# A change to a kernel

A Trainium2 kernel in Tile. Each change is traced through the code before it is run; then its result is given, and at the end why.

## The inputs

From the reference program:

~~~python
D_MODEL = 1024
BATCH = 1
SEQ = 256
DEPTH = 1
MIX_WIDTH = D_MODEL
SGU_GROUPS = 4
SGU_CH = D_MODEL // 8
SGU_WIDTH = SGU_GROUPS * SGU_CH
CHUNK = 128
DIFF_HEADS = 4
DIFF_QK_DIM = D_MODEL // 16
DIFF_V_DIM = 2 * DIFF_QK_DIM
DIFF_QK_WIDTH = DIFF_HEADS * 2 * DIFF_QK_DIM
DIFF_WIDTH = DIFF_HEADS * DIFF_V_DIM
Q_BLOCK = 128
IN_WIDTH = 2 * SGU_WIDTH + 2 * DIFF_QK_WIDTH + DIFF_WIDTH
MEM_LEN = 256
MEM_HEADS = 4
MEM_HEAD_DIM = D_MODEL // MEM_HEADS
MEM_WIDTH = MEM_HEADS * MEM_HEAD_DIM
N_GROUPS = 4
EXPERTS_PER_GROUP = 8
N_EXPERTS = N_GROUPS * EXPERTS_PER_GROUP
TOP_K = 2
D_EXPERT = D_MODEL // 2
EXPERT_BLOCK = 128
RMS_EPS = 1e-6
LN_EPS = 1e-5
N_MIXERS = 2
ATT_HEADS = 8
ATT_HEAD_DIM = D_MODEL // ATT_HEADS
MOBA_BLOCK = 256
MOBA_TOPK = 3
MOBA_QUERY_CHUNK = 32
MLSTM_HEADS = 8
MLSTM_DV = D_MODEL // MLSTM_HEADS
MLSTM_DQK = MLSTM_DV // 2
MLSTM_CHUNK = 64
GATE_SOFTCAP = 15.0
D_FF = 4 * D_MODEL
N_ATTN_LAYERS = (DEPTH + N_MIXERS - 1) // N_MIXERS
def setup_inputs(seed=0):
    out = dict(first_inputs(seed))
    for name, value in second_inputs(seed + 1).items():
        if name != "x":
            out[name + "_2"] = value
    return out
def setup_inputs(seed=0):
    import zlib
    import numpy as np
    out = dict(_drawn_inputs(seed))
    spreads = {}
    factors = {'sgu_ln_b': 3.914,
     'lambda_k1': 4.558,
     'lambda_q2': 4.616,
     'norm_xq': 2.844,
     'norm_mem': 3.618,
     'b_router_group': 50.016,
     'b_router_expert': 30.916,
     'norm_ffn': 3.055}
    for name, (base, spread) in spreads.items():
        noise = np.random.default_rng([zlib.crc32(name.encode()), seed]).standard_normal(out[name].shape)
        drawn = base * np.exp(spread * noise) if base else spread * noise
        out[name] = __import__('jax').numpy.asarray(drawn.astype(out[name].dtype))
    for name, factor in factors.items():
        out[name] = (out[name] * factor).astype(out[name].dtype)
    return out
~~~

## The kernel

This version passes the check below. Parts that the changes do not touch are left out, as marked.

~~~python
from contextlib import ExitStack
import concourse.bass as bass
import concourse.tile as tile
from concourse import mybir
from concourse._compat import with_exitstack
from concourse.bass import ds
F32 = mybir.dt.float32
F32R = mybir.dt.float32r
BF = mybir.dt.bfloat16
I32 = mybir.dt.int32
U32 = mybir.dt.uint32
AF = mybir.ActivationFunctionType
OP = mybir.AluOpType
AX = mybir.AxisListType
NEG = -1.0e30
RMS_EPS = 1e-6
LN_EPS = 1e-5
MAGIC = float(0x5F3759DF)
LAMBDA_INIT = 0.8 - 0.6
CAP = 64
NE = 32
STRIDE = 256
RAW = 6
RAW2 = 2
SPL = 6
POOLQ = (1,)
S0, S1, S2, S3 = 2, 3, 3, 4
UNITS = (0, 1, 4, 5, 6, 7, 2, 3)
class K:
    def __init__(self, tc, I, out):
        self.tc = tc
        self.nc = tc.nc
        self.I = I
        self.out = out
        self.raw2 = None
        self.turn = 0
    def raw_tile(self):
        t = self.turn % (RAW + RAW2)
        self.turn += 1
        pool = self.raw if self.raw2 is None or t < RAW else self.raw2
        return pool.tile([128, 2048], F32, name="raw")
def bcast_rows(ap, n):
    return bass.AP(tensor=ap.tensor, offset=ap.offset, ap=[[0, 128], [1, n]])
C1, C2, C3, C4 = -0.49999818, 0.37500049, -0.31400037, 0.27413783
def rsqrt(k, v, n, scale=None):
    nc = k.nc
    seed = small(k, n, "rqi", dt=I32)
# ... lines 48 to 76 left out
class Chunk:
    def __init__(self, k, src, split=True):
        self.k = k
        a, n = src.shape[1:]
        self.raw, self.his, self.parts = [], [], []
        for h in range(2):
            raw = k.raw_tile()
            k.nc.sync.dma_start(raw.rearrange("p (a n) -> p a n", n=n), src[:, h * a // 2:(h + 1) * a // 2])
            self.raw.append(raw)
        if split:
            self.split()
    def quarter(self, i):
        return self.raw[i // 2][:, (i % 2) * 1024:(i % 2) * 1024 + 1024]
    def high(self):
        hi = self.k.whi.tile([128, 1024], F32R, name="whi")
        self.k.nc.scalar.activation(hi, self.quarter(len(self.his)), AF.Copy)
        self.his.append(hi)
        return len(self.his) == 4
    def low(self, eng=None):
        k, i = self.k, len(self.parts)
        lo = k.wlo.tile([128, 1024], F32R, name="wlo")
        eng = eng or (k.nc.gpsimd if i in POOLQ else k.nc.vector)
        eng.tensor_tensor(lo, self.quarter(i), self.his[i].bitcast(F32), op=OP.subtract)
        self.parts.append((self.his[i], lo))
        return i == 3
    def split(self):
        while not (self.high(), self.low())[1]:
            pass
        return self
    def unit(self, u):
        hi, lo = self.parts[u // 2]
        s = slice((u % 2) * 512, (u % 2) * 512 + 512)
        return hi[:, s], lo[:, s]
def cols(w, c0):
    return w[:, c0:c0 + 512].rearrange("(kt p) n -> p kt n", p=128)
def rows(w, r0):
    return w[r0:r0 + 512, :].rearrange("(ft p) n -> p ft n", p=128)
def tok(tb):
    return slice(tb * 128, tb * 128 + 128)
def half(n):
    return slice(n * 512, n * 512 + 512)
def mm3(nc, out, lhs, rhs, start, stop):
    (lh, ll), (rh, rl) = lhs, rhs
    nc.tensor.matmul(out, lh, rh, start=start, stop=False, skip_group_check=True)
    nc.tensor.matmul(out, lh, rl, start=False, stop=False, skip_group_check=True)
    nc.tensor.matmul(out, ll, rh, start=False, stop=stop, skip_group_check=True)
def token_major(k, xT, chunk, in_turn=False):
    xh, xl = xT
    ps = [k.acc.tile([128, 512], F32, name="acc") for _ in range(2)]
    order = [(kt, tb) for kt in UNITS for tb in range(2)]
    if in_turn:
        order.sort(key=lambda o: o[1])
    for kt, tb in order:
        t = tok(tb)
        mm3(k.nc, ps[tb], (xh[:, kt, t], xl[:, kt, t]), chunk.unit(kt), kt == UNITS[0], kt == UNITS[-1])
    return ps
def feature_major(k, xT, chunk, pool):
    xh, xl = xT
    for pair in range(2):
        ps = pool.tile([128, 2, 256], F32, name="acc" if pool is k.acc else "wk")
        for r in range(2):
            f = tok(2 * pair + r)
            for kt in UNITS:
                wh, wl = chunk.unit(kt)
                mm3(k.nc, ps[:, r], (wh[:, f], wl[:, f]), (xh[:, kt], xl[:, kt]),
                    kt == UNITS[0], kt == UNITS[-1])
        yield pair, ps
def load_gain(k, name):
    gb = k.pa.tile([128, 1024], F32, name="gb", bufs=2)
    src = k.I[name]
    k.nc.gpsimd.dma_start(gb, bcast_rows(src, 1024))
    return gb
def small(k, n, name, bufs=4, dt=F32):
    return k.sm.tile([128, n], dt, name=name if n <= 2 else name + "8", bufs=bufs if n <= 2 else 2)
def mean_sq(k, src, junk=None):
    m = small(k, 1, "ms", 8)
    if junk is None:
        junk = k.wk.tile([128, 512], F32, name="wk")
    k.nc.scalar.activation(junk, src, AF.Square, scale=1.0 / 32, accum_out=m)
    return m
def rms(k, parts):
    v = small(k, 1, "rv")
    if len(parts) == 1:
        k.nc.vector.tensor_scalar(v, parts[0], RMS_EPS, None, op0=OP.add)
    else:
        k.nc.vector.tensor_scalar(v, parts[0], parts[1], RMS_EPS, op0=OP.add, op1=OP.add)
    return rsqrt(k, v, 1)
def diagonal(k, r):
    diag = k.pa.tile([128, 128], F32, name="diag", bufs=2)
    k.nc.vector.tensor_scalar(diag, k.ident, r, None, op0=OP.mult)
    return diag
def split_T(k, y, xT, tb, r=None, halves=(0, 1)):
    nc = k.nc
    xh, xl = xT
    diag = k.ident if r is None else diagonal(k, r)
    for q in halves:
        ps = k.wk.tile([128, 4, 128], F32, name="wk")
        for j in range(4):
            nc.tensor.matmul(ps[:, j], y[:, tok(4 * q + j)], diag, start=True, stop=True)
        d = (slice(None), slice(4 * q, 4 * q + 4), tok(tb))
        nc.scalar.activation(xh[d], ps, AF.Copy)
        nc.vector.tensor_sub(xl[d], ps, xh[d].bitcast(F32))
def new_T(k):
    xh = k.pa.tile([128, 8, 256], F32R, name="hTh", bufs=2)
    xl = k.pa.tile([128, 8, 256], F32R, name="hTl", bufs=2)
    return xh, xl
def project_add(k, xT, w, gb, perm=False):
    nc, x = k.nc, k.x
    y = k.pa.tile([128, 2, 1024], F32, name="big8", bufs=1)
# ... lines 186 to 188 left out
        for tb, ps in enumerate(token_major(k, xT, c, in_turn=(n == 1))):
# ... lines 190 to 199 left out
def setup(k, const):
    nc, I = k.nc, k.I
    x = const.tile([128, 2, 1024], F32, name="x")
    for tb in range(2):
        nc.sync.dma_start(x[:, tb], I["x"][0, tok(tb), :])
    k.x = x
    ident = const.tile([128, 128], F32, name="ident")
    nc.gpsimd.memset(ident, 1.0)
    nc.gpsimd.affine_select(ident, ident, pattern=[[-1, 128]], compare_op=OP.is_equal, fill=0.0,
                            base=0, channel_multiplier=1)
    k.ident = ident
    di = k.pa.tile([128, 384], I32, name="gb", bufs=2)
    nc.gpsimd.iota(di[:, 0:128], pattern=[[1, 128]], base=0, channel_multiplier=-1)
    nc.gpsimd.iota(di[:, 128:384], pattern=[[1, 256]], base=-128, channel_multiplier=-1)
    dn = const.tile([128, 384], F32, name="dn")
    nc.vector.tensor_copy(dn, di)
    for c0 in (0, 256):
# ... lines 217 to 219 left out
def softmax_parts(k, s, n, p):
    nc = k.nc
    nm = small(k, n, "nm")
    nc.vector.tensor_reduce(nm, s, axis=AX.X, op=OP.max, negate=True)
    sm = small(k, n, "sme")
    for i in range(n):
        nc.scalar.activation(p[:, i], s[:, i], AF.Exp, bias=nm[:, i:i + 1],
                             accum_out=sm[:, i:i + 1])
    rs = small(k, n, "rs")
    nc.vector.reciprocal(rs, sm)
    return rs
def first_mixers(k):
    nc, tc, I = k.nc, k.tc, k.I
    x = k.x
    with ExitStack() as ctx:
        pb = ctx.enter_context(tc.tile_pool(name="pb", bufs=1))
        def a4(shape):
            return pb.tile(shape, F32, name="a4", bufs=7)
        def t2(shape):
            return pb.tile(shape, F32, name="t2", bufs=5)
        wi = I["w_in"][0]
        hT = new_T(k)
        y = k.pa.tile([128, 2, 1024], F32, name="big8", bufs=1)
        gmix = k.pa.tile([128, 1024], F32, name="gb", bufs=2)
        nc.sync.dma_start(gmix, bcast_rows(I["norm_mix"], 1024))
        for tb in range(2):
# ... lines 246 to 250 left out
        for tb, ps in enumerate(token_major(k, hT, c)):
# ... lines 252 to 254 left out
        for j, ps in feature_major(k, hT, c, k.acc):
            nc.scalar.activation(qT[:, 2 * j:2 * j + 2], ps, AF.Copy, scale=64 ** -0.5)
        gmem = k.pa.tile([128, 1024], F32, name="gb", bufs=2)
        nc.sync.dma_start(gmem, bcast_rows(I["norm_mem"], 1024))
        mem = k.pa.tile([128, 2, 1024], F32, name="big8", bufs=1)
# ... lines 260 to 263 left out
        subln = pb.tile([128, 1], F32, name="subln")
        nc.sync.dma_start(subln, I["diff_subln"].rearrange("o p -> p o"))
        lng = pb.tile([128, 512], F32, name="lng")
        nc.sync.dma_start(lng, bcast_rows(I["sgu_ln_g"], 512))
        lnb = pb.tile([128, 512], F32, name="lnb")
        nc.sync.dma_start(lnb, bcast_rows(I["sgu_ln_b"], 512))
        bs = pb.tile([128, 512], F32, name="bs")
# ... lines 271 to 275 left out
        for j, ps in feature_major(k, hT, c, k.acc):
# ... lines 277 to 279 left out
        ls = pb.tile([128, 2], F32, name="ls")
        nc.vector.tensor_reduce(ls, lt, axis=AX.X, op=OP.add)
        le = pb.tile([128, 2], F32, name="le")
        nc.scalar.activation(le, ls, AF.Exp)
        lam = pb.tile([128, 1], F32, name="lam")
# ... lines 285 to 288 left out
        for tb in range(2):
# ... lines 290 to 293 left out
        S = {}
        def diff_scores(h):
            s = pb.tile([128, 2, 384], F32, name="t3", bufs=2)
            S[h] = s
            for m in range(2):
                r = slice(m * 64, m * 64 + 64)
                sp = k.wk.tile([128, 384], F32, name="wk")
# ... lines 301 to 313 left out
        def diff_values(h):
            if not po:
                po.extend(k.acc.tile([128, 4, 128], F32, name="acc") for _ in range(2))
            p = S[h][:, 0]
            pt = k.wk.tile([128, 384], F32, name="wk")
# ... lines 319 to 329 left out
        for tb, ps in enumerate(token_major(k, hT, c)):
            nc.scalar.activation(val[:, tb], ps, AF.Copy)
        st = t2([128, 8, 6])
        mv = pb.tile([128, 8, 2], F32, name="mv")
# ... lines 334 to 344 left out
        for tb in range(2):
# ... lines 346 to 350 left out
        for j, ps in feature_major(k, hT, c, k.acc):
# ... lines 352 to 358 left out
        def mem_k(n):
            c = Chunk(k, cols(wkv, n * 512))
            t = a4([128, 4, 256])
            kmT.append(t)
            for j, ps in feature_major(k, mT, c, k.acc):
                nc.scalar.activation(t[:, 2 * j:2 * j + 2], ps, AF.Copy)
                yield
        for j, _ in enumerate(mem_k(0)):
            diff_values(2 + j)
        mh, ml = new_T(k)
        os, oss = [], pb.tile([128, 2, 4], F32, name="oss")
# ... lines 370 to 380 left out
        pw = k.wk.tile([128, 512], F32, name="wk")
# ... lines 382 to 385 left out
        for tb in range(2):
            t = tok(tb)
            sp = k.wk.tile([128, 4, 128], F32, name="wk")
# ... lines 389 to 395 left out
        for _ in mem_k(1):
            pass
        for qb in range(2):
            o = os[qb]
            nc.vector.tensor_mul(o, o, ro[:, qb * 4:qb * 4 + 4, None].to_broadcast([128, 4, 128]))
            pt = k.wk.tile([128, 4, 128], F32, name="wk")
# ... lines 402 to 407 left out
        def mem_v(n):
            c = Chunk(k, cols(wkv, 1024 + n * 512))
            t = a4([128, 2, 512])
            vm.append(t)
            for tb, ps in enumerate(token_major(k, mT, c)):
                nc.scalar.activation(t[:, tb], ps, AF.Copy)
        def mem_q(n, hq):
            c = Chunk(k, cols(I["w_q_mem"][0], n * 512))
            t = a4([128, 4, 256])
            qm.append(t)
            for j, ps in feature_major(k, hq, c, k.acc):
                nc.scalar.activation(t[:, 2 * j:2 * j + 2], ps, AF.Copy, scale=256 ** -0.5)
        y, parts = project_add(k, (mh, ml), I["w_out"][0], gxq)
        hq = new_T(k)
        for tb in range(2):
# ... lines 423 to 425 left out
        PR = {}
        def scores(h):
            for qb in range(2):
                sp = k.wk.tile([128, 1, 256], F32, name="wk")
                for d in range(2):
                    f = 2 * h + d
                    nc.tensor.matmul(sp[:, 0], qm[f // 4][:, f % 4, tok(qb)], kmT[f // 4][:, f % 4],
                                     start=(d == 0), stop=(d == 1))
                p = t2([128, 1, 256])
                rs = softmax_parts(k, sp, 1, p)
                nc.vector.tensor_scalar(p[:, 0], p[:, 0], rs, None, op0=OP.mult)
                PR[h, qb] = p
        oT = []
        def attend(h):
# ... lines 440 to 443 left out
            for qb in range(2):
                pt = k.wk.tile([128, 2, 128], F32, name="wk")
# ... lines 446 to 448 left out
            po = k.wk.tile([128, 2, 256], F32, name="wk")
# ... lines 450 to 467 left out
def route_tables(k, R):
    nc, I = k.nc, k.I
    mp = rp = R.mp
    wr = rp.tile([128, 8, 36], F32, name="wr")
    nc.gpsimd.dma_start(wr[:, :, 0:4], I["w_router_group"][0].rearrange("(kt p) n -> p kt n", p=128))
    nc.gpsimd.dma_start(wr[:, :, 4:36], I["w_router_expert"][0].rearrange("(kt p) n -> p kt n", p=128))
    gc = rp.tile([128, 8], F32, name="gc")
    nc.gpsimd.dma_start(gc, I["norm_ffn"].rearrange("o (kt p) -> p (o kt)", p=128))
    rb = rp.tile([128, 36], F32, name="rb")
    nc.gpsimd.dma_start(rb[:, 0:4], bcast_rows(I["b_router_group"], 4))
    nc.gpsimd.dma_start(rb[:, 4:36], bcast_rows(I["b_router_expert"], 32))
    ii = rp.tile([128, 2, 64], I32, name="ii")
    nc.gpsimd.iota(ii, pattern=[[STRIDE, 2], [1, 64]], base=0, channel_multiplier=0)
    R.iof = iof = mp.tile([128, 128], F32, name="iof")
    nc.vector.tensor_copy(iof, ii.rearrange("p a b -> p (a b)"))
    im = rp.tile([128, 2, 64], I32, name="ii")
    nc.gpsimd.iota(im, pattern=[[0, 2], [1, 64]], base=0, channel_multiplier=0)
    imod = rp.tile([128, 128], F32, name="imod")
    nc.vector.tensor_copy(imod, im.rearrange("p a b -> p (a b)"))
    ri = rp.tile([128, NE], I32, name="ri")
    nc.gpsimd.iota(ri[0:64], pattern=[[STRIDE, NE]], base=0, channel_multiplier=1)
    nc.gpsimd.iota(ri[64:128], pattern=[[STRIDE, NE]], base=0, channel_multiplier=1)
    R.rowid = rowid = mp.tile([128, NE], F32, name="rowid")
    nc.vector.tensor_copy(rowid, ri)
    gi = rp.tile([128, 16], I32, name="gi")
    nc.gpsimd.iota(gi, pattern=[[2 * STRIDE, 16]], base=0, channel_multiplier=0)
    gbase = rp.tile([128, 16], F32, name="gbase")
    nc.vector.tensor_copy(gbase, gi)
    R.fold = fold = mp.tile([128, 64], F32, name="fold")
    nc.vector.tensor_copy(fold[0:64], k.ident[0:64, 0:64])
    nc.vector.tensor_copy(fold[64:128], k.ident[64:128, 64:128])
    tri = rp.tile([128, 128], BF, name="tri")
# ... lines 500 to 502 left out
    ones = rp.tile([128, 128], BF, name="ones")
    nc.gpsimd.memset(ones, 1.0)
    R.tables = imod, gbase, tri, ones, wr, rb, gc
class Router:
    def __init__(self, k, R):
        self.k, self.R = k, R
        rp = R.mp
        self.hT = k.pa.tile([128, 8, 256], F32, name="hTl", bufs=2)
        self.gp = rp.tile([128, 2, 8], F32, name="gp")
        k.nc.vector.memset(self.gp, NEG)
        self.lg = rp.tile([128, 2, NE], F32, name="lg")
        self.g8 = rp.tile([128, 2, 8], F32, name="g8")
        self.gi8 = rp.tile([128, 2, 8], U32, name="gi8")
        self.e8 = rp.tile([128, 2, 8], F32, name="e8")
        self.oh = rp.tile([128, 2, 2, NE], F32, name="oh")
        self.pos = rp.tile([128, 2, 2], F32, name="pos")
        self.lp = [k.wk.tile([128, 36], F32, name="wk") for _ in range(2)]
    def gains(self):
        wr, rb, gc = self.R.tables[4:]
        self.k.nc.vector.tensor_mul(wr, wr, gc[:, :, None].to_broadcast([128, 8, 36]))
    def transposed(self, tb, n, copy):
        nc = self.k.nc
        ps = self.k.wk.tile([128, 4, 128], F32, name="wk")
        for j in range(4):
            nc.tensor.transpose(ps[:, j], self.k.x[:, tb, tok(4 * n + j)], self.k.ident)
        out = self.hT[:, 4 * n:4 * n + 4, tok(tb)]
        if copy is nc.scalar:
            copy.activation(out, ps, AF.Copy)
        else:
            copy.tensor_copy(out, ps)
    def logits(self, tb, n):
        wr = self.R.tables[4]
        for kt in range(4 * n, 4 * n + 4):
            self.k.nc.tensor.matmul(self.lp[tb], self.hT[:, kt, tok(tb)], wr[:, kt],
                                    start=(kt == 0), stop=(kt == 7))
    def groups(self, tb, r):
        nc, lp, rb, gp = self.k.nc, self.lp[tb], self.R.tables[5], self.gp
        nc.vector.scalar_tensor_tensor(gp[:, tb, 0:4], lp[:, 0:4], r, rb[:, 0:4],
                                       op0=OP.mult, op1=OP.add)
        nc.vector.scalar_tensor_tensor(self.lg[:, tb], lp[:, 4:36], r, rb[:, 4:36],
                                       op0=OP.mult, op1=OP.add)
        nc.vector.max(self.g8[:, tb], gp[:, tb])
        nc.vector.max_index(self.gi8[:, tb], self.g8[:, tb], gp[:, tb])
    def experts(self):
        nc, R, rp, oh = self.k.nc, self.R, self.R.mp, self.oh
        g1 = rp.tile([128, 2, 4], F32, name="g1")
        ep = rp.tile([128, 2, 4, 8], F32, name="ep")
        el = rp.tile([128, 2, 8], F32, name="el")
        ei = rp.tile([128, 2, 8], U32, name="ei")
        self.eid = eid = rp.tile([128, 2, 2], F32, name="eid")
# ... lines 553 to 559 left out
        for tb in range(2):
# ... lines 561 to 568 left out
        self.M = M = rp.tile([128, 2, NE], BF, name="M")
        nc.vector.tensor_add(M, oh[:, :, 0], oh[:, :, 1])
    def counts(self):
        nc, M = self.k.nc, self.M
        tri, ones = self.R.tables[2:4]
        self.pp = pp = self.k.wk.tile([128, 2, NE], F32, name="wk")
        nc.tensor.matmul(pp[:, 0], tri, M[:, 0], start=True, stop=True)
        nc.tensor.matmul(pp[:, 1], ones, M[:, 0], start=True, stop=False)
        nc.tensor.matmul(pp[:, 1], tri, M[:, 1], start=False, stop=True)
    def slots(self):
        nc, R = self.k.nc, self.R
        op = R.mp.tile([128, 4, NE], F32, name="op")
        R.sid = R.mp.tile([128, 2, 2], F32, name="sid")
        for i in range(4):
            tb, kk = divmod(i, 2)
            nc.vector.scalar_tensor_tensor(op[:, i], self.oh[:, tb, kk], 1.0, self.pp[:, tb], op0=OP.mult,
                                           op1=OP.mult, accum_out=self.pos[:, tb, kk:kk + 1])
        nc.vector.scalar_tensor_tensor(R.sid, self.eid, float(STRIDE), self.pos, op0=OP.mult, op1=OP.add)
    def slots_by_group(self):
        nc, R, gbase = self.k.nc, self.R, self.R.tables[1]
        for tb in range(2):
            nc.vector.tensor_tensor(R.sidm[:, tb], R.sid[:, tb, :, None].to_broadcast([128, 2, 16]),
                                    gbase[:, None, :].to_broadcast([128, 2, 16]), op=OP.subtract)
    def exps(self):
        nc, rp, gp, e8 = self.k.nc, self.R.mp, self.gp, self.e8
        gn = rp.tile([128, 2], F32, name="gn")
        nc.vector.tensor_scalar(gn, self.g8[:, :, 0], -1.0, None, op0=OP.mult)
        d = rp.tile([128, 2], F32, name="d")
        nc.vector.tensor_sub(d, e8[:, :, 1], e8[:, :, 0])
        ge = rp.tile([128, 2, 4], F32, name="ge")
        self.gs = gs = rp.tile([128, 2], F32, name="gs")
        for tb in range(2):
            nc.scalar.activation(ge[:, tb], gp[:, tb, 0:4], AF.Exp, bias=gn[:, tb:tb + 1],
                                 accum_out=gs[:, tb:tb + 1])
        self.ed = rp.tile([128, 2], F32, name="ed")
        nc.scalar.activation(self.ed, d, AF.Exp)
    def weights(self):
        nc, R, rp = self.k.nc, self.R, self.R.mp
        imod = R.tables[0]
        den = rp.tile([128, 2], F32, name="den")
        nc.vector.scalar_tensor_tensor(den, self.ed, 1.0, self.gs, op0=OP.add, op1=OP.mult)
        self.w = w = rp.tile([128, 2, 2], F32, name="w")
        nc.vector.reciprocal(w[:, :, 0], den)
        nc.vector.tensor_mul(w[:, :, 1], w[:, :, 0], self.ed)
        self.po = rp.tile([128, 4, 128], F32, name="usb", bufs=2)
# ... lines 614 to 616 left out
        self.wf = rp.tile([128, 4, NE], F32, name="wf")
        nc.vector.tensor_mul(self.wf, self.oh.rearrange("p t k e -> p (t k) e"),
                             w.rearrange("p t k -> p (t k)")[:, :, None].to_broadcast([128, 4, NE]))
    def row_weights(self):
        k, nc, R = self.k, self.k.nc, self.R
        pw = k.wk.tile([128, NE], F32, name="wk")
        for i in range(4):
            nc.tensor.matmul(pw, self.po[:, i], self.wf[:, i], start=(i == 0), stop=(i == 3))
        nc.vector.tensor_copy(R.wc, pw)
    def rows(self):
        k, nc, R = self.k, self.k.nc, self.R
        ps = k.wk.tile([128, 2, 256], F32, name="wk")
        for kk in range(2):
            for tb in range(2):
                nc.tensor.transpose(ps[:, kk, tok(tb)], R.sid[:, tb, kk:kk + 1].to_broadcast([128, 128]),
                                    k.ident)
        nc.vector.tensor_copy(R.P, ps)
    def overflow(self):
        k, nc, R, rp, oh = self.k, self.k.nc, self.R, self.R.mp, self.oh
        ov = rp.tile([128, 2, 2], F32, name="ov")
        nc.vector.tensor_scalar(ov, self.pos, float(CAP), None, op0=OP.is_ge)
        wo = rp.tile([128, 2, 2], F32, name="wo")
        nc.vector.tensor_mul(wo, self.w, ov)
        for tb in range(2):
            nc.vector.tensor_scalar(R.wov[:, tb], oh[:, tb, 0], wo[:, tb, 0:1], None, op0=OP.mult)
            nc.vector.scalar_tensor_tensor(R.wov[:, tb], oh[:, tb, 1], wo[:, tb, 1:2], R.wov[:, tb],
                                           op0=OP.mult, op1=OP.add)
        self.ovs = rp.tile([128, 1], F32, name="ovs")
        nc.vector.tensor_reduce(self.ovs, ov, axis=AX.XY, op=OP.add)
    def flag(self):
        k, nc, R = self.k, self.k.nc, self.R
        pf = k.wk.tile([1, 128], F32, name="wk")
        nc.tensor.transpose(pf, self.ovs, k.ident)
        ff = R.mp.tile([1, 1], F32, name="ff")
        nc.vector.tensor_reduce(ff, pf, axis=AX.X, op=OP.add)
        nc.vector.tensor_copy(R.flag, ff)
class Routing:
    pass
def moe(k, oT):
    nc, tc, I = k.nc, k.tc, k.I
    x = k.x
    wg, wu, wd = I["w_gate"][0], I["w_up"][0], I["w_down"][0]
    R = Routing()
    with ExitStack() as ctx:
        R.mp = mp = ctx.enter_context(tc.tile_pool(name="moe", bufs=1))
        R.rp = mp
        R.P = mp.tile([128, 2, 256], F32, name="P")
        R.sidm = mp.tile([128, 2, 2, 16], F32, name="sidm")
        R.wc = mp.tile([128, NE], F32, name="wc")
        R.wov = mp.tile([128, 2, NE], F32, name="wov")
        R.flag = mp.tile([1, 1], I32, name="flag")
        k.raw2 = R.raw2 = ctx.enter_context(tc.tile_pool(name="raw2", bufs=RAW2))
        k.turn = 0
        route_tables(k, R)
        gain = load_gain(k, "norm_ffn")
# ... lines 672 to 674 left out
        for tb, ps in enumerate(token_major(k, oT, c)):
            xs = x[:, tb, 0:512]
            nc.vector.tensor_add(xs, xs, ps)
            parts[tb].append(mean_sq(k, xs, mp.tile([128, 512], F32, name="usb", bufs=2)))
        last = Chunk(k, cols(w_o, 512))
        def load(e, kind):
            if kind < 2:
                src = (wg, wu)[kind][e].rearrange("(p kt) n -> p kt n", p=128)
            else:
                src = wd[e].rearrange("(p ft) n -> p ft n", p=128)
            return Chunk(k, src, split=False)
# ... lines 686 to 689 left out
        def load_ahead():
            while order and len(loaded) < (RAW + RAW2) // 2:
                c = order.pop(0)
                chunks[c] = load(*c)
                loaded.append(chunks[c])
        def his(n):
            for _ in range(n):
                load_ahead()
                if loaded:
                    lows.append(loaded[0])
                    if loaded[0].high():
                        loaded.pop(0)
        def los(n, eng=None):
            for c in lows[:n]:
                c.low(eng)
            del lows[:n]
        def split(n):
            for _ in range(n):
                his(1)
                los(1)
        XG = {}
        def one_hots(g):
            D = mp.tile([128, 2, 128], F32, name="D", bufs=2)
            for tb in range(2):
                s0, s1 = (R.sidm[:, tb, i, g:g + 1] if g else R.sid[:, tb, i:i + 1] for i in range(2))
                d0 = mp.tile([128, 128], F32, name="d0", bufs=2)
# ... lines 716 to 718 left out
                else:
                    d1 = mp.tile([128, 128], F32, name="d1", bufs=1)
# ... lines 721 to 723 left out
            xg = k.pa.tile([128, 2, 8, 2, 64], F32R, name="hTh", bufs=2)
            XG[g] = xg, D
        def gather(g, q):
            xg, D = XG[g]
            ps = k.wk.tile([128, 4, 128], F32, name="wk")
            for j in range(4):
                for tb in range(2):
                    nc.tensor.matmul(ps[:, j], R.h[:, tb, tok(4 * q + j)], D[:, tb],
                                     start=(tb == 0), stop=(tb == 1))
            src = ps.rearrange("p kt (e s) -> p e kt s", e=2)
            hi, lo = (xg[:, :, 4 * q:4 * q + 4, i] for i in range(2))
            nc.scalar.activation(hi, src, AF.Copy)
            nc.vector.tensor_sub(lo, src, hi.bitcast(F32))
        def gu(e, chunk, units=UNITS):
            ps = k.wk.tile([128, 512], F32, name="wk")
            xg = XG[e // 2][0]
            for kt in units:
                st = xg[:, e % 2, kt].rearrange("p h s -> p (h s)")
                for i, w in enumerate(chunk.unit(kt)):
                    nc.tensor.matmul(ps, st, w, start=(kt == units[0] and i == 0),
                                     stop=(kt == units[-1] and i == 1))
            return ps
        def scatter(e, dt, yh, yl):
            for tb in range(2):
                for n in range(2):
                    for i, y in enumerate((yh, yl)):
                        nc.tensor.matmul(macc[tb][n], dt[:, tok(tb)], y[:, half(n)], start=False,
                                         stop=(e == NE - 1 and i == 1), skip_group_check=True)
        gsb = {}
        def gate(e, n=0):
            ps = gu(e, chunks.pop((e, 0)), UNITS if e else range(8))
            split(n)
            g = mp.tile([128, 512], F32, name="gsb", bufs=2)
            nc.scalar.activation(g, ps, AF.Copy)
            gsb[e] = g
        q = Router(k, R)
        y = R.h = k.pa.tile([128, 2, 1024], F32, name="big8", bufs=1)
        acc = [k.acc.tile([128, 512], F32, name="acc") for _ in range(2)]
        def project(tb, units):
            xh, xl = oT
            for kt in units:
                mm3(nc, acc[tb], (xh[:, kt, tok(tb)], xl[:, kt, tok(tb)]), last.unit(kt),
                    kt == UNITS[0], kt == UNITS[-1])
        def add(tb):
            xs = x[:, tb, 512:1024]
            nc.vector.tensor_add(xs, xs, acc[tb])
            parts[tb].append(mean_sq(k, xs, mp.tile([128, 512], F32, name="usb", bufs=2)))
        def gained(tb, n):
            out = y[:, tb].rearrange("t (kt p) -> t p kt", kt=8)[:, n * 64:n * 64 + 64]
            xs, gs = (v[:, half(n)].rearrange("t (p kt) -> t p kt", kt=8) for v in (x[:, tb], gain))
            nc.gpsimd.tensor_tensor(out, xs, gs, op=OP.mult)
        def init(tb):
            for n in range(2):
                macc[tb].append(k.acc.tile([128, 512], F32, name="acc"))
                nc.tensor.matmul(macc[tb][n], k.ident, x[:, tb, half(n)], start=True, stop=False,
                                 skip_group_check=True)
        order_of = {nc.tensor.engine, nc.scalar.engine, nc.vector.engine, nc.gpsimd.engine}
        macc = [[], []]
# ... lines 782 to 831 left out
        pend = None
        with tc.manual_schedule(engines=order_of):
            for e in range(NE):
                ps = gu(e, chunks.pop((e, 1)))
                u = mp.tile([128, 512], F32, name="usb", bufs=2)
# ... lines 837 to 849 left out
                pt = k.wk.tile([128, 2, 4, 64], F32, name="wk")
                for i, t in enumerate((gsb[e], u)):
                    for f in range(4):
                        nc.tensor.matmul(pt[:, i, f], t[:, f:512:4], R.fold, start=True, stop=True)
                if e == NE - 1:
                    scatter(*pend)
                sg = mp.tile([128, 4, 64], F32, name="sg", bufs=2)
                nc.scalar.activation(sg, pt[:, 0], AF.Silu)
                a = mp.tile([128, 4, 64], F32, name="a", bufs=2)
                nc.vector.tensor_mul(a, sg, pt[:, 1])
                ahl = mp.tile([128, 4, 2, 64], F32R, name="ahl", bufs=2)
# ... lines 861 to 863 left out
                if g < NE // 2:
                    gather(g, e % 2)
                split(S2)
                if e + 1 < NE:
                    gate(e + 1)
                if e == 0:
                    q.row_weights()
                if e == 1:
                    q.flag()
                split(S3 - (e == NE - 2))
                c = chunks.pop((e, 2))
                py = [k.wk.tile([128, 512], F32, name="wk") for _ in range(2)]
                for u in UNITS:
                    f, n = divmod(u, 2)
                    st = ahl[:, f].rearrange("p a b -> p (a b)")
                    for i, w in enumerate(c.unit(u)):
                        nc.tensor.matmul(py[n], st, w, start=(u < 2 and i == 0),
                                         stop=(u in UNITS[-2:] and i == 1), skip_group_check=True)
                t0 = mp.tile([128, 2, 256], F32, name="t0", bufs=1)
                nc.gpsimd.tensor_scalar(t0, R.P, R.rowid[:, e:e + 1], None, op0=OP.is_equal)
                dt = mp.tile([128, 256], F32R, name="dt", bufs=2)
# ... lines 885 to 887 left out
                y8 = k.pa.tile([128, 2, 1024], F32R, name="hTl", bufs=2)
                yh, yl = y8[:, 0], y8[:, 1]
                for n in range(2):
                    s = half(n)
                    nc.scalar.activation(yh[:, s], py[n], AF.Copy, scale=R.wc[:, e:e + 1])
                    nc.vector.scalar_tensor_tensor(yl[:, s], py[n], R.wc[:, e:e + 1], yh[:, s].bitcast(F32),
                                                   op0=OP.mult, op1=OP.subtract)
                pend = (e, dt, yh, yl)
                if e == 3:
                    gf = load_gain(k, "norm_final")
                    g1 = load_gain(k, "norm_mix_pre_2")
                if e == 6:
                    nc.gpsimd.tensor_tensor(g1, g1, gf, op=OP.mult)
        scatter(*pend)
        k.raw2 = None
        wq = I["attn_w_qkv_2"][0]
        ahead = [Chunk(k, cols(wq, c0), split=(c0 == 0)) for c0 in (0, 1024, 2048)]
        spill(k, R, macc)
    return macc, gf, g1, ahead
def spill(k, R, macc):
    nc, tc, I = k.nc, k.tc, k.I
    n_over = nc.values_load(R.flag[0:1, 0:1], min_val=0, max_val=512)
    with tc.If(n_over > 0):
        hT = k.pa.tile([128, 8, 256], F32, name="hTl", bufs=2)
        for kt in range(8):
            ps = k.wk.tile([128, 256], F32, name="wk")
            for tb in range(2):
                nc.tensor.transpose(ps[:, tok(tb)], R.h[:, tb, tok(kt)], k.ident)
            nc.scalar.activation(hT[:, kt], ps, AF.Copy)
        with tc.For_i(0, NE, 1) as e:
            def half_load(name, j):
                w = R.raw2.tile([128, 2048], F32, name="raw")
                src = I[name][0][ds(e, 1)].rearrange("o (p a) n -> p (o a) n", p=128)
                a, n = src.shape[1:]
                nc.sync.dma_start(w.rearrange("p (a n) -> p a n", n=n), src[:, j * a // 2:(j + 1) * a // 2])
                return w
            pg = [[k.wk.tile([128, 512], F32, name="wk") for _ in range(2)] for _ in range(2)]
            for i, name in enumerate(("w_gate", "w_up")):
                for j in range(2):
                    w = half_load(name, j)
                    for kt in range(4):
                        for tb in range(2):
                            nc.tensor.matmul(pg[tb][i], hT[:, 4 * j + kt, tok(tb)], w[:, half(kt)],
                                             start=(j == 0 and kt == 0), stop=(j == 1 and kt == 3))
            aT = []
            for tb in range(2):
                a = R.mp.tile([128, 512], F32, name="gsb", bufs=2)
                nc.scalar.activation(a, pg[tb][0], AF.Silu)
                nc.vector.tensor_mul(a, a, pg[tb][1])
                pt = k.wk.tile([128, 4, 128], F32, name="wk")
                for f in range(4):
                    nc.tensor.transpose(pt[:, f], a[:, f:512:4], k.ident)
                t = R.mp.tile([128, 4, 128], F32, name="usb", bufs=2)
                nc.scalar.activation(t, pt, AF.Copy)
                aT.append(t)
            py = [[k.wk.tile([128, 512], F32, name="wk") for _ in range(2)] for _ in range(2)]
            for j in range(2):
                w = half_load("w_down", j)
                for f in range(2):
                    for tb in range(2):
                        for n in range(2):
                            nc.tensor.matmul(py[tb][n], aT[tb][:, 2 * j + f], w[:, half(2 * f + n)],
                                             start=(j == 0 and f == 0), stop=(j == 1 and f == 1))
            for tb in range(2):
                for n in range(2):
                    ys = R.mp.tile([128, 512], F32, name="gsb", bufs=2)
                    nc.vector.tensor_scalar(ys, py[tb][n], R.wov[:, tb, ds(e, 1)], None, op0=OP.mult)
                    nc.tensor.matmul(macc[tb][n], k.ident, ys, start=False, stop=True,
                                     skip_group_check=True)
def add_normed(k, acc, ug, gb, tb, s2):
    nc, x = k.nc, k.x
    s4 = small(k, 1, "s4")
    nc.vector.tensor_mul(s4, s2, s2)
    v = None
    for n in range(2):
        m = mean_sq(k, acc[n])
        nc.vector.tensor_mul(ug[:, half(n)], acc[n], gb[:, half(n)])
        v0, v = v, small(k, 1, "rv")
        nc.vector.tensor_scalar(v, m, s4, RMS_EPS if n == 0 else v0, op0=OP.mult, op1=OP.add)
    r = rsqrt(k, v, 1, s2)
    for n in range(2):
        s = half(n)
        nc.vector.scalar_tensor_tensor(x[:, tb, s], ug[:, s], r, x[:, tb, s], op0=OP.mult, op1=OP.add)
        yield n
def second(k, macc, gf, gG, ahead):
    nc, tc, I = k.nc, k.tc, k.I
    x = k.x
    with ExitStack() as ctx:
        p3 = ctx.enter_context(tc.tile_pool(name="p3", bufs=1))
        def a4(shape, dt=F32):
            return p3.tile(shape, dt, name="a4", bufs=6)
        ones = p3.tile([128, 128], F32, name="ones")
        nc.gpsimd.memset(ones, 1.0)
        hT = new_T(k)
        y = k.pa.tile([128, 2, 1024], F32, name="big8", bufs=1)
        vs = p3.tile([128, 4], F32, name="vs")
        for tb in range(2):
            z = a4([128, 1024])
            for n in range(2):
                nc.vector.tensor_mul(z[:, half(n)], macc[tb][n], gG[:, half(n)])
                split_T(k, z, hT, tb, halves=(n,))
        for tb in range(2):
            px, py = [], []
            for n in range(2):
                xs, ys = x[:, tb, half(n)], y[:, tb, half(n)]
                px.append(mean_sq(k, macc[tb][n], xs))
                nc.vector.tensor_mul(ys, macc[tb][n], gf[:, half(n)])
                py.append(mean_sq(k, ys, xs))
            v1, v2 = vs[:, tb:tb + 1], vs[:, 2 + tb:3 + tb]
# ... lines 997 to 999 left out
            nc.vector.tensor_scalar(v2, v1, RMS_EPS, my, op0=OP.mult, op1=OP.add)
        r4 = rsqrt(k, vs, 4)
        rb = p3.tile([128, 256], F32, name="rb")
        pr = k.wk.tile([128, 256], F32, name="wk")
        for tb in range(2):
            nc.tensor.matmul(pr[:, tok(tb)], ones, diagonal(k, r4[:, 2 + tb:3 + tb]), start=True, stop=True)
        nc.vector.tensor_copy(rb, pr)
        for tb in range(2):
            nc.vector.tensor_scalar(x[:, tb], y[:, tb], r4[:, tb:tb + 1], None, op0=OP.mult)
        gm = load_gain(k, "norm_mix_post_2")
        g2 = load_gain(k, "norm_ffn_pre_2")
        wq = I["attn_w_qkv_2"][0]
        oh, ol = new_T(k)
        def by_token(out, ps, scale):
            nc.vector.scalar_tensor_tensor(out, ps, scale, rb[:, None, :].to_broadcast([128, 2, 256]),
                                           op0=OP.mult, op1=OP.mult)
        for hf in range(2):
            c = ahead[0] if hf == 0 else Chunk(k, cols(wq, 512))
            qT = a4([128, 4, 256])
            for j, ps in feature_major(k, hT, c, k.acc):
                by_token(qT[:, 2 * j:2 * j + 2], ps, 128 ** -0.5)
            c = ahead[1].split() if hf == 0 else Chunk(k, cols(wq, 1536))
            kT = a4([128, 4, 256])
            for j, ps in feature_major(k, hT, c, k.acc):
                by_token(kT[:, 2 * j:2 * j + 2], ps, 1.0)
            c = ahead[2].split() if hf == 0 else Chunk(k, cols(wq, 2560))
            v = a4([128, 2, 512])
            for tb, ps in enumerate(token_major(k, hT, c)):
                nc.scalar.activation(v[:, tb], ps, AF.Copy, scale=r4[:, 2 + tb:3 + tb])
            for hh in range(4):
                h = 4 * hf + hh
                sp = k.wk.tile([128, 384], F32, name="wk")
                nc.tensor.matmul(sp[:, 0:128], qT[:, hh, 0:128], kT[:, hh, 0:128], start=True, stop=True)
                nc.tensor.matmul(sp[:, 128:384], qT[:, hh, 128:256], kT[:, hh], start=True, stop=True)
                s = p3.tile([128, 384], F32, name="sc", bufs=2)
                nc.vector.scalar_tensor_tensor(s, k.dn, 2.0 ** -(h + 1.0), sp, op0=OP.mult, op1=OP.add)
                pt = k.wk.tile([128, 384], F32, name="wk")
                for qb, c0, c1 in ((0, 0, 128), (1, 128, 384)):
                    p = s[:, None, c0:c1]
                    rs = softmax_parts(k, p, 1, p)
                    nc.vector.tensor_scalar(p[:, 0], p[:, 0], rs, None, op0=OP.mult)
                    for kb in range(qb + 1):
                        nc.tensor.transpose(pt[:, c0 + kb * 128:c0 + kb * 128 + 128],
                                            p[:, 0, tok(kb)], k.ident)
                pT = p3.tile([128, 384], F32, name="pT", bufs=2)
                nc.scalar.activation(pT, pt, AF.Copy)
                po = k.wk.tile([128, 256], F32, name="wk")
                f = tok(hh)
                nc.tensor.matmul(po, v[:, 0, f], pT[:, 0:256], start=True, stop=False, skip_group_check=True)
                nc.tensor.matmul(po[:, 128:256], v[:, 1, f], pT[:, 256:384], start=False, stop=True,
                                 skip_group_check=True)
                nc.scalar.activation(oh[:, h], po, AF.Copy)
                nc.vector.tensor_sub(ol[:, h], po, oh[:, h].bitcast(F32))
        xg = [a4([128, 1024]) for _ in range(2)]
        gmg = p3.tile([128, 1024], F32, name="gmg")
        for tb in range(2):
            nc.gpsimd.tensor_tensor(xg[tb], x[:, tb], g2, op=OP.mult)
        nc.gpsimd.tensor_tensor(gmg, gm, g2, op=OP.mult)
        acc = [[], []]
        ug = k.pa.tile([128, 2, 1024], F32, name="big8", bufs=1)
        z = [a4([128, 1024]) for _ in range(2)]
        parts = [[], []]
        for n in range(2):
            c = Chunk(k, cols(I["attn_w_o_2"][0], n * 512))
            for tb, ps in enumerate(token_major(k, (oh, ol), c, in_turn=(n == 1))):
                parts[tb].append(mean_sq(k, ps))
                nc.vector.tensor_mul(z[tb][:, half(n)], ps, gmg[:, half(n)])
                acc[tb].append(ps)
        hT = new_T(k)
        s2 = []
        for tb in range(2):
            r = rms(k, parts[tb])
            for n in range(2):
                s = half(n)
                nc.vector.scalar_tensor_tensor(z[tb][:, s], z[tb][:, s], r, xg[tb][:, s],
                                               op0=OP.mult, op1=OP.add)
                split_T(k, z[tb], hT, tb, halves=(n,))
            px = []
            for n in range(2):
                s = half(n)
                nc.vector.tensor_mul(ug[:, tb, s], acc[tb][n], gm[:, s])
                nc.vector.scalar_tensor_tensor(x[:, tb, s], ug[:, tb, s], r, x[:, tb, s],
# ... lines 1082 to 1084 left out
            t = p3.tile([128, 1], F32, name="s2", bufs=2)
# ... lines 1086 to 1089 left out
        acc = [[k.acc.tile([128, 512], F32, name="acc") for _ in range(2)] for _ in range(2)]
        def up(j):
            c = Chunk(k, cols(wu, j * 512))
            ah = a4([128, 4, 256], F32R)
            al = a4([128, 4, 256], F32R)
            for pair, ps in feature_major(k, hT, c, k.wk):
                rl = p3.tile([128, 2, 256], F32, name="rl", bufs=2)
                nc.scalar.activation(rl, ps, AF.Relu)
                q = slice(2 * pair, 2 * pair + 2)
                nc.scalar.activation(ah[:, q], rl, AF.Square)
                nc.vector.tensor_mul(rl, rl, rl)
                nc.vector.tensor_sub(al[:, q], rl, ah[:, q].bitcast(F32))
            return ah, al
        def down(j, a):
            ah, al = a
            c = Chunk(k, rows(wd, j * 512))
            order = [(tb, u // 2, u % 2) for u in UNITS for tb in range(2)]
            if j == 7:
                order.sort(key=lambda o: o[0])
            for tb, f, n in order:
                t = tok(tb)
                mm3(nc, acc[tb][n], (ah[:, f, t], al[:, f, t]), c.unit(2 * f + n),
                    j == 0 and f == 0, j == 7 and f == UNITS[-1] // 2)
# ... lines 1113 to 1117 left out
        ug = k.pa.tile([128, 2, 1024], F32, name="big8", bufs=1)
        for tb in range(2):
# ... lines 1120 to 1122 left out
def model(ctx: ExitStack, tc: tile.TileContext, I, out):
    k = K(tc, I, out)
    const = ctx.enter_context(tc.tile_pool(name="const", bufs=1))
    k.sm = ctx.enter_context(tc.tile_pool(name="small", bufs=1))
    k.raw = ctx.enter_context(tc.tile_pool(name="rawp", bufs=RAW))
    k.whi = ctx.enter_context(tc.tile_pool(name="whip", bufs=SPL))
    k.wlo = ctx.enter_context(tc.tile_pool(name="wlop", bufs=SPL))
    k.pa = ctx.enter_context(tc.tile_pool(name="pa", bufs=1))
    k.acc = ctx.enter_context(tc.tile_pool(name="accp", bufs=4, space=bass.MemoryType.PSUM))
    k.wk = ctx.enter_context(tc.tile_pool(name="wkp", bufs=4, space=bass.MemoryType.PSUM))
# ... lines 1133 to 1135 left out
_INS = ['x', 'mem', 'norm_mix', 'w_in', 'sgu_ln_g', 'sgu_ln_b', 'sgu_w', 'sgu_b', 'lambda_q1',
# ... lines 1137 to 1141 left out
def kernel(**inputs):
# ... lines 1143 to 1149 left out
    for name in _INS:
        a = _np.ascontiguousarray(inputs[name])
        arrays[f"in_{name}"] = a
        aps[name] = nc.dram_tensor(f"in_{name}", a.shape, _mybir.dt.from_np(a.dtype),
                                   kind="ExternalInput").ap()
    out = nc.dram_tensor("out_0", (1, 256, 1024), F32, kind="ExternalOutput").ap()
# ... lines 1156 to 1160 left out
~~~

## The check

Each version is built for the chip and then run in the instruction-level simulator with its race detector on. The run must end, and the outputs must be finite and agree with the reference within bounds. A version can fail by a data race, a semaphore race, a deadlock, NaN or inf, wrong values, a read of memory that it has not written, or a refusal by the build. The simulator fills memory that was never written with NaN and refuses most reads of bytes that still belong to an earlier tile. Tile gives a tile its slot at its first write; tiles of one tag take their slots in the order in which the code first writes them, while other ready work may be reordered; a deadlock over slots is found when the kernel is built.

## Change 1, to the kernel above

~~~diff
--- before.py
+++ after.py
@@ -120,9 +120,10 @@
     nc.tensor.matmul(out, lh, rh, start=start, stop=False, skip_group_check=True)
     nc.tensor.matmul(out, lh, rl, start=False, stop=False, skip_group_check=True)
     nc.tensor.matmul(out, ll, rh, start=False, stop=stop, skip_group_check=True)
-def token_major(k, xT, chunk, in_turn=False):
+def token_major(k, xT, chunk, in_turn=False, pool=None):
     xh, xl = xT
-    ps = [k.acc.tile([128, 512], F32, name="acc") for _ in range(2)]
+    pool = pool or k.acc
+    ps = [pool.tile([128, 512], F32, name="acc" if pool is k.acc else "wk") for _ in range(2)]
     order = [(kt, tb) for kt in UNITS for tb in range(2)]
     if in_turn:
         order.sort(key=lambda o: o[1])
@@ -898,13 +899,36 @@
                     g1 = load_gain(k, "norm_mix_pre_2")
                 if e == 6:
                     nc.gpsimd.tensor_tensor(g1, g1, gf, op=OP.mult)
-        scatter(*pend)
-        k.raw2 = None
-        wq = I["attn_w_qkv_2"][0]
-        ahead = [Chunk(k, cols(wq, c0), split=(c0 == 0)) for c0 in (0, 1024, 2048)]
-        spill(k, R, macc)
-    return macc, gf, g1, ahead
-def spill(k, R, macc):
+            k.raw2 = None
+            wq = I["attn_w_qkv_2"][0]
+            ahead = [Chunk(k, cols(wq, c0), split=False) for c0 in (2048, 0, 1024)]
+            z = R.raw2.tile([128, 2, 1024], F32, name="raw")
+            hT = new_T(k)
+            head = macc, g1, z, hT
+            scatter(*pend)
+            gained_T(k, *head)
+        ahead[0].split()
+        spill(k, R, macc, head)
+    return macc, gf, hT, ahead
+def gained_T(k, macc, gain, z, hT):
+    nc = k.nc
+    xh, xl = hT
+    todo = None
+    def low(d, ps):
+        nc.vector.tensor_sub(xl[d], ps, xh[d].bitcast(F32))
+    for tb in range(2):
+        for n in range(2):
+            nc.vector.tensor_mul(z[:, tb, half(n)], macc[tb][n], gain[:, half(n)])
+            if todo:
+                low(*todo)
+            ps = k.wk.tile([128, 4, 128], F32, name="wk")
+            for j in range(4):
+                nc.tensor.transpose(ps[:, j], z[:, tb, tok(4 * n + j)], k.ident)
+            d = (slice(None), slice(4 * n, 4 * n + 4), tok(tb))
+            nc.scalar.activation(xh[d], ps, AF.Copy)
+            todo = d, ps
+    low(*todo)
+def spill(k, R, macc, head):
     nc, tc, I = k.nc, k.tc, k.I
     n_over = nc.values_load(R.flag[0:1, 0:1], min_val=0, max_val=512)
     with tc.If(n_over > 0):
@@ -954,6 +978,7 @@
                     nc.vector.tensor_scalar(ys, py[tb][n], R.wov[:, tb, ds(e, 1)], None, op0=OP.mult)
                     nc.tensor.matmul(macc[tb][n], k.ident, ys, start=False, stop=True,
                                      skip_group_check=True)
+        gained_T(k, *head)
 def add_normed(k, acc, ug, gb, tb, s2):
     nc, x = k.nc, k.x
     s4 = small(k, 1, "s4")
@@ -969,7 +994,7 @@
         s = half(n)
         nc.vector.scalar_tensor_tensor(x[:, tb, s], ug[:, s], r, x[:, tb, s], op0=OP.mult, op1=OP.add)
         yield n
-def second(k, macc, gf, gG, ahead):
+def second(k, macc, gf, hT, ahead):
     nc, tc, I = k.nc, k.tc, k.I
     x = k.x
     with ExitStack() as ctx:
@@ -978,14 +1003,8 @@
             return p3.tile(shape, dt, name="a4", bufs=6)
         ones = p3.tile([128, 128], F32, name="ones")
         nc.gpsimd.memset(ones, 1.0)
-        hT = new_T(k)
         y = k.pa.tile([128, 2, 1024], F32, name="big8", bufs=1)
         vs = p3.tile([128, 4], F32, name="vs")
-        for tb in range(2):
-            z = a4([128, 1024])
-            for n in range(2):
-                nc.vector.tensor_mul(z[:, half(n)], macc[tb][n], gG[:, half(n)])
-                split_T(k, z, hT, tb, halves=(n,))
         for tb in range(2):
             px, py = [], []
             for n in range(2):
@@ -1013,19 +1032,24 @@
         def by_token(out, ps, scale):
             nc.vector.scalar_tensor_tensor(out, ps, scale, rb[:, None, :].to_broadcast([128, 2, 256]),
                                            op0=OP.mult, op1=OP.mult)
+        def values(c, **how):
+            v = a4([128, 2, 512])
+            for tb, ps in enumerate(token_major(k, hT, c, **how)):
+                nc.scalar.activation(v[:, tb], ps, AF.Copy, scale=r4[:, 2 + tb:3 + tb])
+            return v
         for hf in range(2):
-            c = ahead[0] if hf == 0 else Chunk(k, cols(wq, 512))
+            if hf == 0:
+                v = values(ahead[0], in_turn=True, pool=k.wk)
+            c = ahead[1].split() if hf == 0 else Chunk(k, cols(wq, 512))
             qT = a4([128, 4, 256])
             for j, ps in feature_major(k, hT, c, k.acc):
                 by_token(qT[:, 2 * j:2 * j + 2], ps, 128 ** -0.5)
-            c = ahead[1].split() if hf == 0 else Chunk(k, cols(wq, 1536))
+            c = ahead[2].split() if hf == 0 else Chunk(k, cols(wq, 1536))
             kT = a4([128, 4, 256])
             for j, ps in feature_major(k, hT, c, k.acc):
                 by_token(kT[:, 2 * j:2 * j + 2], ps, 1.0)
-            c = ahead[2].split() if hf == 0 else Chunk(k, cols(wq, 2560))
-            v = a4([128, 2, 512])
-            for tb, ps in enumerate(token_major(k, hT, c)):
-                nc.scalar.activation(v[:, tb], ps, AF.Copy, scale=r4[:, 2 + tb:3 + tb])
+            if hf == 1:
+                v = values(Chunk(k, cols(wq, 2560)))
             for hh in range(4):
                 h = 4 * hf + hh
                 sp = k.wk.tile([128, 384], F32, name="wk")
~~~

### Trace

1. Hunks in order.
 - `token_major` gains `pool`; its two [128,512] tiles come from tag "acc" or "wk", both PSUM, one bank each.
 - The end of `moe`: `k.raw2 = None`, three `ahead` chunks (order 2048, 0, 1024, unsplit), `z` from `R.raw2`, `new_T`, `scatter(*pend)` and `gained_T` move inside `manual_schedule`; `ahead[0].split()` and `spill(..., head)` follow. The return holds `hT` where `g1` was.
 - New `gained_T`: `z`, four "wk" tiles, `xh`, `xl`.
 - `spill` calls `gained_T` again inside the `If`.
 - `second` takes `hT`, loses its `new_T` and two "a4" tiles, and computes first-half values first through `k.wk`.

2. Names. `moe` returned `macc, gf, g1, ahead` and now returns `macc, gf, hT, ahead`; `second` takes four arguments in that order. The call in `model` is left out, so only the equal count and order can be checked. `head = macc, g1, z, hT` unpacks to `gained_T(k, macc, gain, z, hT)`, which matches. `second` no longer reads `gG` in a printed line, and the local name `hT` inside `spill` does not touch the tuple in `head`.

3. Raw slots of `ahead`. With `k.raw2 = None`, `raw_tile` always returns `k.raw`; three chunks take 3 x 2 = 6 tiles, and `RAW = 6`. Their DMAs wait for the last expert tiles to be subtracted by `low`. All those lows precede in program order, since `c.unit(u)` at e=31 needs all four parts of its chunk. `ahead` waits for nothing that comes after it.

4. Does `z` find a slot? It is [128,2,1024] F32, 8 KiB, like [128,2048], under tag "raw" of `R.raw2` with `bufs=RAW2`, 2. Its first write is the multiply for (0,0), after every expert `low`. One of the two slots is therefore free.

5. Does `z` starve `spill`? It stays live through the `If`, because the last `gained_T(k, *head)` writes it. `half_load` then has one slot left. Each `w` is loaded, read by its matmuls, and not read after the next load: j=0, j=1 for gate, the same for up, then down. Slots come from a free pool, so the next `w` takes the slot the previous one released, with no wait on `z`. Overlap is lost but no cycle forms.

6. hTh and hTl, two slots each.
 - At the end hTl holds y8(30) and y8(31). `if e == NE - 1: scatter(*pend)` finishes with y8(30) during trip 31, so `xl` takes that slot; y8(31) stays for the last `scatter`.
 - hTh: xg for groups 14 and 15. Group 14's last reader is `gu(29, ...)`, so `xh` takes its slot.
 - In `spill`, the [128,8,256] hTl tile needs a second slot: y8(31), released by the last scatter, which precedes.
 - In `second`, `oh, ol` take the second slots, then the third `new_T` waits for the first pair, whose last readers are the K/Q/V projections of hf=1, all earlier.

7. In-order engines in `gained_T` under the manual schedule.
 - Vector: mul(00), mul(01), low(00), mul(10), low(01), mul(11), low(10), low(11).
 - Tensor: scatter(31), then T(00), T(01), T(10), T(11). Scalar: a(00) to a(11).
 - mul(00) waits for scatter(31); T(00) for mul(00); a(00) for T(00); low(00) for a(00). Every wait points to an earlier item.
 - "wk" has four slots, and the two `py` tiles of e=31 are released by the `yh` and `yl` operations, queued before mul(00). No cycle exists.

8. PSUM rules. Each macc tile is one of four banks of "acc". The transposes write separate "wk" banks; a `first_mm` clear covers only its own bank x quadrants, as the Trainium skill states in "PSUM — Partial Sum Buffer", so macc's bits survive for `spill`'s `start=False` matmul. Tile orders the vector read of macc against the PE writes, and scalar's and vector's reads of one `ps` are ordered because `low` needs `xh[d]`, which the scalar read produces. Could mul read macc before its end? It depends on all matmuls into that tile.

9. Operands. `tensor_mul(z, macc, gain)` has one PSUM input; `tensor_sub(xl[d], ps, xh[d])` has one; the skill's limit of one PSUM tensor input for VectorE holds. The fp32 transpose takes `z` and `k.ident`, both F32, into F32 PSUM, where a transpose writes its input dtype. The shapes agree: `ps` [128,4,128] against `xh[:, 4n:4n+4, tok(tb)]`.

10. Is the data right? `g1` was multiplied by `gf` at e=6, before `gained_T`. Feature block 4n+j of `z` is transposed into kt=4n+j, the same layout as `split_T` with `k.ident`. All four (tb, n) pairs are written, so `xh` and `xl` are complete. On overflow, `spill` adds to macc and `gained_T` rewrites `z`, `xh` and `xl` completely from the final macc. Without overflow the first version is already final.

11. "gb", two slots: `gf` and `g1`. `gm` in `second` waits for g1's release after the `If`; `g2` waits for gf's last use, in the `ys` multiplies. Both precede their loads.

12. Chunk order. `ahead` = (2048 V, 0 Q, 1024 K). `values(ahead[0])`, Q from `ahead[1]`, K from `ahead[2]`; hf=1 uses 512, 1536, 2560. The columns and scales match the old pairing.

13. Split slots: `SPL = 6`. `ahead[0]` holds four hi and four lo. `ahead[1].split()` gets two, then waits for quarters read by `values`. With `in_turn`, tb=0 walks all units before tb=1, so quarters are released only in the second half. Nothing in `values` needs `ahead[1]`, so that wait ends.

14. `values` in "wk": two tiles, written after `pr`; `pr` is released by the copy to `rb`. `v` is scaled with `r4`, computed earlier. The start flag at UNITS[0] and stop at UNITS[-1], 3, hold per tile for either order. The macc readers (`mean_sq`, `ys`) do not need these tiles, and the "acc" tiles of `feature_major` come after macc's release.

15. "a4", six slots: v, qT, kT, qT, kT, v, then xg x 2 and z x 2, which take slots of tiles already consumed. Two tiles fewer are requested than before.

16. Pools. `z` belongs to the moe stack and is last touched in `spill`, inside that stack. `hT` belongs to `k.pa`, the chunks to `k.raw`, `k.whi` and `k.wlo`, all outliving `moe`.

17. Weighing. The riskiest new access is `z` living in a two-slot pool across the `If`. It is closed by `half_load` keeping only one `w` live at a time. hTl is the next riskiest, closed by the early scatter of e=30. No fault stands on the printed lines; the forecast is that the version will pass, with residual doubt on the slot handling inside the loop of `spill` and the unseen call.

Verdict before the run: it passes the check (chance of passing: 86 in 100).

### Result

The version deadlocked.

~~~text
DeadlockException: Deadlock detected!
Tile raw_7941 (needed by I-7925, BassTileLoopBlock from kernel.py::941) is waiting for a slot of tag 'raw' (without tag= or offset=, a tile's tag is its name) of pool 'raw2' (bufs=2); only 1 of that tag's slots is held (by raw_7817), but this control-flow block can't start until as many are free as its body uses.
If the tiles on a line above must be live at the same time, raise bufs= for their tag or give some of them another tag.
  line 1180, in kernel: with _tile.TileContext(nc) as tc:
~~~

## Trying a fix

The loop block in `spill` asks for slots of tag 'raw' in pool 'raw2' (bufs=2) for raw_7941, and cannot start until as many are free as its body uses. The body's `half_load` draws six such tiles, so it uses both slots. One is held by raw_7817, which is `z`, the line `z = R.raw2.tile(...)` that the change added: `gained_T` writes it before the `If`, and the second `gained_T(k, *head)` uses the same tile after the loop, so it stays live across the block. Step 5 counted one slot as enough. No value of `z` must survive: each call writes all of it before transposing it. The repair can end its life before the loop. A tile made inside each call does so without more SBUF, where a larger bufs= would cost 8 KiB.

~~~diff
--- before.py
+++ after.py
@@ -903,7 +903,6 @@
             wq = I["attn_w_qkv_2"][0]
             ahead = [Chunk(k, cols(wq, c0), split=False) for c0 in (2048, 0, 1024)]
-            z = R.raw2.tile([128, 2, 1024], F32, name="raw")
             hT = new_T(k)
-            head = macc, g1, z, hT
+            head = macc, g1, R.raw2, hT
             scatter(*pend)
             gained_T(k, *head)
@@ -911,6 +910,7 @@
         spill(k, R, macc, head)
     return macc, gf, hT, ahead
-def gained_T(k, macc, gain, z, hT):
+def gained_T(k, macc, gain, pool, hT):
     nc = k.nc
+    z = pool.tile([128, 2, 1024], F32, name="raw")
     xh, xl = hT
     todo = None
~~~

The first `z` is released by its last transpose, before the `If`, so both 'raw' slots can be free for the loop. The second `z` is first written after the loop, because its multiply reads the final `macc`, and by then the `half_load` tiles are released. Pool sizes stay the same. `xl` still holds one of two hTl slots while `spill` uses one more, which fits. The remaining risk is a later fault in `second` that this deadlock hid. Chance of passing: 84 in 100.

The patched version passed the check.

The pass confirms that the build finds slots once `z` is made per call; it does not show whether the overflow branch ran, and the patched version was not run on a chip. The patch cures the fault and gives up no part of the change. "each call writes all of it before transposing it" is false: each half of a `tb` is written, then transposed, in turn. A tag of its own in `R.mp` is another, untested place.

## Why change 1 failed

The deciding rule is in the message: "this control-flow block can't start until as many are free as its body uses". A tile of a tag that the body uses, like `z`, that is used on both sides of the `For_i` block but not in it therefore counts against the block for its whole length. In the kernel before the change, no tile allocated from `raw2` outlived the expert loop, so both slots were free when the loop in `spill` was reached.

On a chip. The build stops while the instructions are being ordered, so no program exists and nothing reaches a chip.

The trace in hindsight. Step 5 asked the right question and closed it wrongly: "Slots come from a free pool, so the next `w` takes the slot the previous one released, with no wait on `z`. Overlap is lost but no cycle forms." It did not weigh what the block needs free at its start.

Step 17 repeats the error when it says that the access "is closed by `half_load` keeping only one `w` live at a time". Step 4 is right that a slot is free for `z`'s first write, but that does not settle how long it is held. Step 16 looked at pool lifetime only and missed the same point. The patched version keeps the pool and shortens the life of the tile.

To carry over. When a change keeps a tile in use across a control-flow block, such as the `For_i` loop here, compare the slots that the block's body uses of that tag with `bufs` minus the slots held across the block by tiles that the body does not use. That the body needs only one such tile live at a time did not lower the count here: the block still had to find both slots free at its start.
